# A change to a kernel

A Trainium2 kernel in Tile for eight cores. Each change is traced through the code before it is run; then its result is given, and at the end why.

## The inputs

From the reference program:

~~~python
D_MODEL = 1024
BATCH = 1
SEQ = 1024
DEPTH = 1
N_HEADS = 16
HEAD_DIM = 64
ATTN_WIDTH = N_HEADS * HEAD_DIM
KV_LATENT = 128
IDX_HEADS = 8
IDX_DIM = 64
TOPK_MAX = 256
Q_BLOCK = 128
RNN_WIDTH = 1024
RNN_BLOCKS = 16
RNN_BLOCK_DIM = RNN_WIDTH // RNN_BLOCKS
CONV_WIDTH = 4
LRU_C = 8.0
NORM_EPS = 1e-6
SPLITS = (ATTN_WIDTH, KV_LATENT, IDX_HEADS * IDX_DIM, IDX_DIM, IDX_HEADS, ATTN_WIDTH, RNN_WIDTH, RNN_WIDTH, 2 * D_MODEL)
IN_WIDTH = sum(SPLITS)
kernel_name = 'hybrid_dsa_rglru_gated_block'
_drawn_inputs = setup_float32
def setup_float32(seed: int = 0) -> dict:
    key = jax.random.key(0)
    ks = jax.random.split(key, 24)
    f32 = jnp.float32
    def nrm(k, shape, scale):
        return jax.random.normal(k, shape, f32) * scale
    u = jax.random.uniform(ks[20], (DEPTH, RNN_WIDTH), f32, minval=0.9, maxval=0.999)
    return {
        'x': jax.random.normal(ks[0], (BATCH, SEQ, D_MODEL), f32),
        'norm_gain': 1.0 + nrm(ks[1], (DEPTH, D_MODEL), 0.01),
        'w_in': nrm(ks[2], (DEPTH, D_MODEL, IN_WIDTH), D_MODEL ** -0.5),
        'b_merge': nrm(ks[3], (DEPTH, 2 * D_MODEL), 0.01),
        'kv_norm_gain': 1.0 + nrm(ks[4], (DEPTH, KV_LATENT), 0.01),
        'w_uk': nrm(ks[5], (DEPTH, N_HEADS, KV_LATENT, HEAD_DIM), KV_LATENT ** -0.5),
        'w_uv': nrm(ks[6], (DEPTH, N_HEADS, KV_LATENT, HEAD_DIM), KV_LATENT ** -0.5),
        'idx_ln_gain': 1.0 + nrm(ks[7], (DEPTH, IDX_DIM), 0.01),
        'idx_ln_bias': nrm(ks[8], (DEPTH, IDX_DIM), 0.01),
        'w_attn_proj': nrm(ks[9], (DEPTH, ATTN_WIDTH, D_MODEL), ATTN_WIDTH ** -0.5),
        'conv_w': nrm(ks[10], (DEPTH, CONV_WIDTH, RNN_WIDTH), CONV_WIDTH ** -0.5),
        'conv_b': nrm(ks[11], (DEPTH, RNN_WIDTH), 0.01),
        'w_rg_a': nrm(ks[12], (DEPTH, RNN_BLOCKS, RNN_BLOCK_DIM, RNN_BLOCK_DIM), RNN_BLOCK_DIM ** -0.5),
        'b_rg_a': nrm(ks[13], (DEPTH, RNN_WIDTH), 0.01),
        'w_rg_x': nrm(ks[14], (DEPTH, RNN_BLOCKS, RNN_BLOCK_DIM, RNN_BLOCK_DIM), RNN_BLOCK_DIM ** -0.5),
        'b_rg_x': nrm(ks[15], (DEPTH, RNN_WIDTH), 0.01),
        'lru_lambda': jnp.log(u) - jnp.log1p(-u),
        'w_rnn_proj': nrm(ks[16], (DEPTH, RNN_WIDTH, D_MODEL), RNN_WIDTH ** -0.5),
        'w_out': nrm(ks[17], (DEPTH, D_MODEL, D_MODEL), D_MODEL ** -0.5),
        'final_norm_gain': 1.0 + nrm(ks[18], (D_MODEL,), 0.01),
    }
def setup_float32(seed=0):
    import zlib
    import numpy as np
    out = dict(_drawn_inputs(seed))
    spreads = {}
    factors = {'norm_gain': 3.038,
     'b_merge': 25.393,
     'kv_norm_gain': 8.0,
     'idx_ln_gain': 4.535,
     'idx_ln_bias': 6.169,
     'conv_b': 8.0,
     'b_rg_a': 64.0,
     'b_rg_x': 64.0,
     'final_norm_gain': 33.701}
    for name, (base, spread) in spreads.items():
        noise = np.random.default_rng([zlib.crc32(name.encode()), seed]).standard_normal(out[name].shape)
        drawn = base * np.exp(spread * noise) if base else spread * noise
        out[name] = __import__('jax').numpy.asarray(drawn.astype(out[name].dtype))
    for name, factor in factors.items():
        out[name] = (out[name] * factor).astype(out[name].dtype)
    return out
def setup_inputs():
    return {k: jnp.asarray(v).astype(jnp.bfloat16) for k, v in setup_float32(0).items()}
~~~

## The kernel

This version passes the check below. Parts that the changes do not touch are left out, as marked.

~~~python
from statistics import NormalDist
import numpy as np
import concourse.bass as bass
import concourse.tile as tile
from concourse import mybir
from concourse.kernels.custom_comms.mesh import (
    tile_mesh_allgather_device,
    tile_mesh_alltoall_device,
)
AF = mybir.ActivationFunctionType
ALU = mybir.AluOpType
AX = mybir.AxisListType
BF = mybir.dt.bfloat16
F32 = mybir.dt.float32
HF = mybir.dt.float16
WSC = 16.0
GROUPS = [list(range(8))]
ALL = ("core_a", "core_b", "hbm")
H = 16
NEG = -1.0e30
KMAX = 256
N_COUNT = 6
CNEG = -1.0e15
OFF_Q, OFF_A, OFF_G, OFF_XR, OFF_GR, OFF_M = 0, 1024, 1736, 2760, 3784, 4808
NA = 712
def input_shard_spec():
    return {
        "conv_w": (None, None, ALL),
        "conv_b": (None, ALL),
        "w_rg_a": (None, ALL, None, None),
        "b_rg_a": (None, ALL),
        "w_rg_x": (None, ALL, None, None),
        "b_rg_x": (None, ALL),
        "lru_lambda": (None, ALL),
    }
def _constants():
    slopes = np.exp2(-8.0 * np.arange(1, H + 1, dtype=np.float64) / H)
    hi = slopes.astype(np.float16)
    aug = np.zeros((128, H + 1024), np.float16)
# ... lines 40 to 54 left out
def kernel(tc, ins, outs):
    nc = tc.nc
    pid = nc.partition_id()
# ... lines 58 to 60 left out
    cdram = nc.inline_tensor(ctab, name="ctab")
    tvdram = nc.inline_tensor(tvtab, name="tvtab")
    from contextlib import ExitStack
    with ExitStack() as es:
        const = es.enter_context(tc.sbuf_pool(name="const", bufs=1))
        wp = es.enter_context(tc.sbuf_pool(name="wp", bufs=1))
        big = es.enter_context(tc.sbuf_pool(name="big", bufs=1))
        wk = es.enter_context(tc.sbuf_pool(name="wk", bufs=2))
        sm = es.enter_context(tc.sbuf_pool(name="sm", bufs=2))
        ps = es.enter_context(tc.psum_pool(name="ps", bufs=2))
        def psA(name):
            return ps.tile([128, 1024], F32, tag="A", bufs=2, name=name)
        def psB(name):
            return ps.tile([128, 512], F32, tag="B", bufs=4, name=name)
        def psT(name, dt=HF):
            return ps.tile([128, 8, 128], dt, tag="B", bufs=4, name=name)
        identf = const.tile([128, 128], F32, name="identf")
        nc.gpsimd.iota(identf[:], pattern=[[1, 128]], base=0, channel_multiplier=-1,
                       allow_small_or_imprecise_dtypes=True)
        nc.scalar.preload_act_table_set("natural_log_exp_and_others")
        rga = const.tile([128, 2, 128], BF, name="rga")
        nc.gpsimd.memset(rga[:], 0.0)
        wA = wp.tile([128, 8, NA], BF, tag="wA", name="wA")
        nc.sync.dma_start(out=wA[:], in_=w_in[:, :, OFF_A:OFF_A + NA])
        xT = big.tile([128, 8, 1024], BF, tag="X16", name="xT")
        for b in range(2):
            nc.sync.dma_start_transpose(out=xT[:, :, 512 * b:512 * b + 512], in_=x[512 * b:512 * b + 512, :])
        xa = []
        for i in range(4):
            t = big.tile([128, 2, 1024], BF, tag=f"p{i}", name=f"xp{i}")
            nc.sync.dma_start(out=t[:], in_=x[256 * i:256 * i + 256, :].rearrange("(a p) n -> p a n", p=128))
            xa += [t[:, 0, :], t[:, 1, :]]
        prow = const.tile([16, 128], BF, name="prow")
        prow2 = const.tile([16, 128], BF, name="prow2")
        nc.scalar.dma_start(out=prow[0:8, :], in_=ins["norm_gain"][0].rearrange("(k p) -> k p", p=128))
        xo = const.tile([128, 1024], BF, name="xo")
        nc.scalar.dma_start(out=xo[0:64, :], in_=x[bass.ds(pid * 64, 64), :])
        nc.scalar.dma_start(out=xo[64:128, :], in_=x[bass.ds(pid * 64 + 512, 64), :])
        gB = const.tile([128, 1024], BF, tag="gB", name="gB")
        nc.scalar.dma_start(out=gB[:], in_=ins["norm_gain"][0].partition_broadcast(128))
        def brow(name, ap, n):
            t = const.tile([128, n], BF, name=name)
            nc.scalar.dma_start(out=t[:], in_=ap.partition_broadcast(128))
            return t
        lngB = brow("lngB", ins["idx_ln_gain"][0], 64)
        lnbB = brow("lnbB", ins["idx_ln_bias"][0], 64)
        kvB = brow("kvB", ins["kv_norm_gain"][0], 128)
        tv = const.tile([128, 4], F32, name="tv")
        nc.gpsimd.dma_start(out=tv[:], in_=tvdram[bass.ds(pid * 128, 128), :])
        tvec = tv[:, 0:1]
        nc.gpsimd.dma_start(out=prow2[0:4, :], in_=ins["conv_w"][0])
        for n, key in enumerate(("conv_b", "b_rg_a", "b_rg_x", "lru_lambda")):
            nc.gpsimd.dma_start(out=prow2[4 + n:5 + n, :], in_=ins[key][0:1, :])
        for n, key in enumerate(("w_rg_a", "w_rg_x")):
            for b in range(2):
                nc.gpsimd.dma_start(out=rga[64 * b:64 * b + 64, n, 64 * b:64 * b + 64], in_=ins[key][0, b])
        aug = const.tile([128, H + 1024], HF, name="aug")
        nc.gpsimd.dma_start(out=aug[:], in_=cdram[:, :])
        bmB = big.tile([1, 2048], BF, tag="f2", name="bmB")
        nc.gpsimd.dma_start(out=bmB[:], in_=ins["b_merge"][0:1, :])
        wR = wp.tile([128, 2, 8, 128], BF, name="wR")
        nc.sync.dma_start(out=wR[:, 0], in_=w_in[:, :, bass.ds(pid * 128 + OFF_XR, 128)])
        nc.sync.dma_start(out=wR[:, 1], in_=w_in[:, :, bass.ds(pid * 128 + OFF_GR, 128)])
        augL = const.tile([128, H, 64], HF, name="augL")
        nc.gpsimd.tensor_copy(augL[:], aug[:, 0:H].unsqueeze(2).to_broadcast([128, H, 64]))
        identb = const.tile([128, 128], BF, name="identb")
        with tc.high_priority():
            nc.vector.tensor_scalar(out=identb[:], in0=identf[:], scalar1=0.0, scalar2=None, op0=ALU.is_equal)
        ident = const.tile([128, 128], HF, name="ident")
        with tc.high_priority():
            nc.vector.tensor_scalar(out=ident[:], in0=identf[:], scalar1=0.0, scalar2=None, op0=ALU.is_equal)
        nc.vector.tensor_scalar(out=identf[:], in0=identf[:], scalar1=0.0, scalar2=None, op0=ALU.is_equal)
        eps = const.tile([128, 2], F32, name="eps")
        nc.vector.memset(eps[:, 0:1], 1e-6)
        nc.vector.memset(eps[:, 1:2], 1e-30)
        junk = big.tile([128, 1024], HF, name="junk")
        def rsq(out, in_, n, scale=1.0):
            t = sm.tile([128, 16], F32, tag="powt", name="powt")
            nc.scalar.activation(out=t[:, :n], in_=in_, func=AF.Ln, scale=scale, bias=eps[:, 0:1])
            nc.scalar.activation(out=out, in_=t[:, :n], func=AF.Exp, scale=-0.5)
        def rms_rows(src, name):
            ss = sm.tile([128, 1], F32, tag="ss", name=name + "ss")
            nc.scalar.activation(out=junk[:], in_=src, func=AF.Square, accum_out=ss[:])
            rs = sm.tile([128, 1], F32, tag="rs", name=name + "rs")
            rsq(rs[:], ss[:], 1, 1.0 / 1024)
            return rs
        cols = const.tile([128, 16], F32, name="cols")
        ppt = ps.tile([128, 8], BF, tag="A", name="ppt")
        nc.tensor.transpose(ppt[:], prow[0:8, :], identb[0:8, 0:8])
        nc.vector.tensor_copy(cols[:, 0:8], ppt[:])
        gk = const.tile([128, 8], F32, name="gk")
        nc.vector.tensor_scalar(out=gk[:], in0=cols[:, 0:8], scalar1=WSC, scalar2=None, op0=ALU.mult)
        rs_o = rms_rows(xo[:], "o")
        xn_o = big.tile([128, 1024], F32, tag="f4", name="xn_o")
        nc.vector.scalar_tensor_tensor(out=xn_o[:], in0=xo[:], scalar=rs_o[:, 0:1], in1=gB[:],
                                       op0=ALU.mult, op1=ALU.mult)
        xn_h = big.tile([128, 1024], HF, tag="b0", name="xn_h")
        nc.vector.tensor_copy(xn_h[:], xn_o[:])
        xn_l = big.tile([128, 1024], HF, tag="b1", name="xn_l")
        nc.vector.tensor_tensor(out=xn_l[:], in0=xn_o[:], in1=xn_h[:], op=ALU.subtract)
        wkv = wp.tile([128, 8, 256], HF, tag="wkv", name="wkv")
        wk32 = big.tile([128, 8, 64], F32, tag="f3", name="wk32")
        gkB = gk[:].unsqueeze(2)
        nc.gpsimd.tensor_tensor(out=wk32[:], in0=wA[:, :, 640:704], in1=gkB.to_broadcast([128, 8, 64]), op=ALU.mult)
        nc.gpsimd.tensor_tensor(out=wkv[:, :, 0:128], in0=wA[:, :, 0:128], in1=gkB.to_broadcast([128, 8, 128]),
                                op=ALU.mult)
        wkm = sm.tile([128, 8], F32, tag="wkm", name="wkm")
        nc.vector.tensor_reduce(out=wkm[:], in_=wk32[:], axis=AX.X, op=ALU.add)
        nc.vector.tensor_scalar(out=wkm[:], in0=wkm[:], scalar1=-1.0 / 64, scalar2=None, op0=ALU.mult)
        nc.vector.tensor_tensor(out=wk32[:], in0=wk32[:], in1=wkm[:].unsqueeze(2).to_broadcast([128, 8, 64]), op=ALU.add)
        nc.scalar.copy(wkv[:, :, 128:192], wk32[:])
        nc.vector.tensor_tensor(out=wkv[:, :, 192:256], in0=wk32[:], in1=wkv[:, :, 128:192], op=ALU.subtract)
        def own_T(src, name, copy):
            t = const.tile([128, 8, 128], HF, tag=name, name=name)
            pt = ps.tile([128, 8, 128], HF, tag="A", name="pt" + name)
            for k in range(8):
                nc.tensor.transpose(pt[:, k, :], src[:, k * 128:(k + 1) * 128], ident[:])
            copy(t[:], pt[:])
            return t
        xoT = own_T(xn_h, "xoT", nc.scalar.copy)
        xoTl = own_T(xn_l, "xoTl", nc.vector.tensor_copy)
        c_nat = const.tile([128, 8, 128], HF, name="c_nat")
        kn = big.tile([128, 8, 2, 2, 64], HF, tag="b2", name="kn")
        ssx = const.tile([128, 8], F32, name="ssx")
        ssz = const.tile([128, 8, 3], F32, name="ssz")
        rck = const.tile([128, 8, 2], F32, name="rck")
        kT = [const.tile([128, 1024], HF, tag=f"kT{n}", name=f"kT{n}") for n in range(2)]
        cT = const.tile([128, 1024], HF, name="cT")
        def keys_mm(b):
            pzs = []
            for i in range(4 * b, 4 * b + 4):
                if i % 2:
                    nc.vector.scalar_tensor_tensor(out=junk2[:], in0=xa[i], scalar=1.0, in1=xa[i], op0=ALU.mult,
                                                   op1=ALU.mult, accum_out=ssx[:, i:i + 1])
                else:
                    nc.scalar.activation(out=junk[:], in_=xa[i], func=AF.Square, accum_out=ssx[:, i:i + 1])
            for j in range(2):
                pz = ps.tile([128, 2, 192], F32, tag="B", bufs=4, name=f"pz{b}{j}")
                for n in range(2):
                    i = 4 * b + 2 * j + n
                    for k in range(8):
                        st = xT[:, k, i * 128:(i + 1) * 128]
                        nc.tensor.matmul(pz[:, n, :], st, wkv[:, k, 0:192], start=k == 0, stop=False)
                        nc.tensor.matmul(pz[:, n, 128:192], st, wkv[:, k, 192:256], start=False, stop=k == 7)
                sq = wk.tile([128, 2, 192], F32, tag="rl", bufs=3, name=f"sq{b}{j}")
                nc.scalar.activation(out=sq[:], in_=pz[:], func=AF.Square)
                i0 = 4 * b + 2 * j
                nc.vector.tensor_reduce(out=ssz[:, i0:i0 + 2, :], in_=sq[:].rearrange("p a (b c) -> p a b c", c=64),
                                        axis=AX.X, op=ALU.add)
                pzs.append(pz)
            return pzs
        def keys(b, pzs):
            sl = slice(4 * b, 4 * b + 4)
            ez = sm.tile([128, 4], F32, tag="ez", name=f"ez{b}")
            nc.vector.tensor_scalar(out=ez[:], in0=ssx[:, sl], scalar1=WSC * WSC * 1e-6 / 1024,
                                    scalar2=WSC * WSC * 1e-12, op0=ALU.mult, op1=ALU.add)
            mz = sm.tile([128, 4, 2], F32, tag="mz", name=f"mz{b}")
# ... lines 218 to 224 left out
            k32 = sm.tile([128, 4, 64], F32, tag="k32", name=f"k32{b}")
# ... lines 226 to 235 left out
            ptk = ps.tile([128, 2, 4, 128], HF, tag="A", name=f"ptk{b}")
# ... lines 237 to 242 left out
        def latents(b, pzs):
            for j in range(2):
                for n in range(2):
                    i = 4 * b + 2 * j + n
                    nc.vector.scalar_tensor_tensor(out=c_nat[:, i, :], in0=pzs[j][:, n, 0:128],
                                                   scalar=rck[:, i, 0:1], in1=kvB[:], op0=ALU.mult, op1=ALU.mult)
            ptc = ps.tile([128, 4, 128], HF, tag="A", name=f"ptc{b}")
            for j in range(4):
                nc.tensor.transpose(ptc[:, j, :], c_nat[:, 4 * b + j, :], ident[:])
            nc.scalar.copy(cT[:, 512 * b:512 * b + 512], ptc[:].rearrange("p a b -> p (a b)"))
        cbias = big.tile([128, 1024], F32, tag="f5", name="cbias")
        sio = big.tile([128, 1024], F32, tag="f1", name="sio")
        nc.gpsimd.iota(sio[:], pattern=[[1, 1024]], base=0, channel_multiplier=0,
                       allow_small_or_imprecise_dtypes=True)
        nc.gpsimd.tensor_scalar(out=cbias[:], in0=sio[:], scalar1=tvec, scalar2=CNEG,
                                op0=ALU.is_gt, op1=ALU.mult)
        nc.gpsimd.tensor_scalar(out=sio[:], in0=sio[:], scalar1=-1e-9, scalar2=None, op0=ALU.mult)
        nc.gpsimd.tensor_tensor(out=cbias[:], in0=cbias[:], in1=sio[:], op=ALU.add)
        sc = const.tile([128, 1024], F32, name="sc")
        def scores(hf):
            sl = slice(512 * hf, 512 * hf + 512)
            for j in range(8):
                o, m = 64 * (j % 2), j // 2
                pr = psB(f"pr{j}{hf}")
                nc.tensor.matmul(pr[:], qih[o:o + 64, m, :], kT[0][o:o + 64, sl], start=True, stop=False)
                nc.tensor.matmul(pr[:], qih[o:o + 64, m, :], kT[1][o:o + 64, sl], start=False, stop=False)
                nc.tensor.matmul(pr[:], qil[o:o + 64, m, :], kT[0][o:o + 64, sl], start=False, stop=True)
                rl = wk.tile([128, 512], F32, tag="rs", bufs=2, name=f"rl{j}{hf}")
                nc.scalar.activation(out=rl[:], in_=pr[:], func=AF.Relu)
                nc.vector.scalar_tensor_tensor(out=sc[:, sl], in0=rl[:], scalar=wi[:, j:j + 1],
                                               in1=(sc if j else cbias)[:, sl], op0=ALU.mult, op1=ALU.add)
        W = {}
        def wload(name, src):
            t = wp.tile([128, 8, 1024], BF, tag="W", bufs=4, name=name)
            nc.sync.dma_start(out=t[:], in_=src)
            W[name] = t
        wuk = wp.tile([128, 16, 64], BF, name="wuk")
# ... lines 280 to 282 left out
        wuv = wp.tile([128, 16, 64], BF, name="wuv")
# ... lines 284 to 286 left out
        fgB = const.tile([128, 1024], BF, tag="gB", name="fgB")
        nc.sync.dma_start(out=fgB[:], in_=ins["final_norm_gain"][:].partition_broadcast(128))
        ones = const.tile([1, 128], BF, name="ones")
        nc.gpsimd.memset(ones[:], 1.0)
        onesm = const.tile([128, 128], HF, name="onesm")
        nc.gpsimd.memset(onesm[:], 1.0)
        io8 = const.tile([128, 8], F32, name="io8")
        nc.gpsimd.iota(io8[:], pattern=[[1, 8]], base=0, channel_multiplier=0,
                       allow_small_or_imprecise_dtypes=True)
        lowm = const.tile([128, 1], F32, name="lowm")
        nc.gpsimd.memset(lowm[:], CNEG * 0.1)
        ppt2 = ps.tile([128, 8], BF, tag="A", name="ppt2")
        nc.tensor.transpose(ppt2[:], prow2[0:8, :], identb[0:8, 0:8])
        nc.vector.tensor_copy(cols[:, 8:16], ppt2[:])
        wRs = wp.tile([128, 2, 8, 128], HF, name="wRs")
# ... lines 302 to 304 left out
        junk2 = wk.tile([128, 1024], BF, tag="rl", bufs=3, name="junk2")
# ... lines 306 to 312 left out
        qih = const.tile([128, 4, 128], HF, name="qih")
        qil = const.tile([128, 4, 128], HF, name="qil")
# ... lines 315 to 320 left out
        wi = const.tile([128, 8], F32, name="wi")
# ... lines 322 to 326 left out
        S = const.tile([128, 4], F32, name="S")
        M = const.tile([128, 2], F32, name="M")
        sgn = const.tile([128, 4], F32, name="sgn")
        nc.gpsimd.memset(sgn[:, 0:2], 1.0)
        nc.gpsimd.memset(sgn[:, 2:4], -1.0)
        thr = const.tile([128, 4], F32, name="thr")
        nc.gpsimd.memset(thr[:, 0:2], float(KMAX))
        nc.gpsimd.memset(thr[:, 2:4], 0.5 - KMAX)
        bst = const.tile([128, 6], F32, name="bst")
        mv = const.tile([128, 2], F32, name="mv")
        sd = const.tile([128, 1], F32, name="sd")
        slp = const.tile([128, 1], F32, name="slp")
# ... lines 339 to 353 left out
        junkf = big.tile([128, 1024], F32, tag="f4", name="junkf")
        for it in range(N_COUNT):
            nc.vector.tensor_scalar(out=junkf[:], in0=sc[:], scalar1=M[:, 0:1], scalar2=None, op0=ALU.is_ge,
                                    op1=ALU.add, accum_out=M[:, 1:2])
            mk = sm.tile([128, 4], mybir.dt.uint32, tag="mk", name=f"mk{it}")
# ... lines 359 to 364 left out
            if it == 0:
                dm = sm.tile([128, 1], F32, tag="dm", name="dm")
# ... lines 367 to 369 left out
            else:
                D = sm.tile([128, 2], F32, tag="D", name=f"D{it}")
                q_ = sm.tile([128, 1], F32, tag="q_", name=f"q_{it}")
# ... lines 373 to 378 left out
        few = const.tile([128, 1], mybir.dt.uint32, name="few")
        nc.vector.tensor_copy(few[:], tv[:, 3:4])
        zero = const.tile([128, 1], F32, name="zero")
        nc.vector.memset(zero[:], 0.0)
        E = const.tile([128, 2], F32, name="E")
        nc.vector.tensor_scalar(out=E[:, 0:1], in0=S[:, 1:2], scalar1=-float(KMAX), scalar2=None, op0=ALU.add)
        nc.vector.tensor_scalar(out=E[:, 1:2], in0=S[:, 3:4], scalar1=-1.0, scalar2=KMAX - 1.0, op0=ALU.mult, op1=ALU.add)
        isl = const.tile([128, 1], mybir.dt.uint32, name="isl")
        nc.vector.tensor_tensor(out=isl[:], in0=E[:, 0:1], in1=E[:, 1:2], op=ALU.is_le)
        sg_ = const.tile([128, 1], F32, name="sg_")
# ... lines 389 to 392 left out
        dv = big.tile([128, 1024], F32, tag="f5", name="dv")
# ... lines 394 to 396 left out
        v8 = const.tile([128, 8], F32, name="v8")
        nc.vector.max(v8[:], dv[:])
        oh = const.tile([128, 8], F32, name="oh")
        nc.vector.tensor_scalar(out=E[:, 1:2], in0=E[:, 1:2], scalar1=7.0, scalar2=None, op0=ALU.min)
        nc.vector.scalar_tensor_tensor(out=oh[:], in0=io8[:], scalar=E[:, 1:2], in1=v8[:], op0=ALU.is_equal, op1=ALU.mult)
        tau = const.tile([128, 1], F32, name="tau")
# ... lines 403 to 405 left out
        mk01 = big.tile([128, 1024], HF, tag="b0", name="mk01")
        nc.vector.tensor_scalar(out=mk01[:], in0=sc[:], scalar1=S[:, 2:3], scalar2=tau[:, 0:1],
                                op0=ALU.subtract, op1=ALU.is_lt)
        late = wp.tile([128, 8 * NA], HF, tag="wA", name="late")
        olT = late[:, 0:2048].rearrange("p (a b) -> p a b", a=H)
        xc = late[:, 2048:3072]
        sg = late[:, 3072:4096]
        og = late[:, 4096:5120]
        ukT = const.tile([128, 8, 128], HF, name="ukT")
        pt = psT("pt_uk", BF)
# ... lines 416 to 418 left out
        qT = const.tile([128, 8, 128], HF, tag="xoTl", name="qT")
# ... lines 420 to 427 left out
        ql = const.tile([128, 2, H, 64], HF, name="ql")
# ... lines 429 to 439 left out
        nsp = const.tile([128, 2], F32, name="nsp")
        ab = sm.tile([128, 1], F32, tag="ab", name="ab")
# ... lines 442 to 444 left out
        rl_ = sm.tile([128, 1], F32, tag="rl_", name="rl_")
# ... lines 446 to 449 left out
        hb = const.tile([128, 2], F32, name="hb")
        nc.vector.tensor_scalar(out=hb[:], in0=cols[:, 13:15], scalar1=0.5, scalar2=None, op0=ALU.mult)
        dcw = const.tile([128, 4, 128], HF, name="dcw")
        nc.gpsimd.tensor_tensor(out=dcw[:], in0=ident[:].unsqueeze(1).to_broadcast([128, 4, 128]),
                                in1=cols[:, 8:12].unsqueeze(2).to_broadcast([128, 4, 128]), op=ALU.mult)
        rsx = const.tile([128, 8], F32, name="rsx")
        rsq(rsx[:], ssx[:], 8, 1.0 / 1024)
        dr = big.tile([128, 8, 128], HF, tag="b2", name="dr")
# ... lines 458 to 462 left out
        rB = big.tile([128, 1024], F32, tag="f3", name="rB")
        nc.scalar.copy(rB[:], prb[:])
        xr = big.tile([128, 1028], HF, tag="p1", name="xr")
        nc.gpsimd.memset(xr[:, 0:4], 0.0)
        gr = big.tile([128, 1024], F32, tag="p2", name="gr")
        for n, dst in enumerate((xr[:, 4:1028], gr[:])):
# ... lines 469 to 473 left out
            ev = big.tile([128, 1024], F32, tag=f"f{n}", name=f"ev{n}")
# ... lines 475 to 477 left out
        for hf in range(2):
# ... lines 479 to 482 left out
        tr = big.tile([128, 1024], F32, tag="f0", name="tr")
        ti = big.tile([128, 1024], F32, tag="f1", name="ti")
        for n, dst in enumerate((tr, ti)):
# ... lines 486 to 490 left out
        av = big.tile([128, 1024], F32, tag="f2", name="av")
        nc.scalar.activation(out=av[:], in_=tr[:], func=AF.Exp, scale=nsp[:, 0:1], bias=nsp[:, 0:1])
        tl = big.tile([128, 1024], F32, tag="f3", name="tl")
        nc.scalar.activation(out=tl[:], in_=tr[:], func=AF.Tanh, scale=nsp[:, 1:2], bias=nsp[:, 1:2])
        tg = big.tile([128, 1024], F32, tag="p3", name="tg")
# ... lines 496 to 503 left out
        for hf in range(2):
# ... lines 505 to 507 left out
            th = big.tile([128, 512], F32, tag=f"b{hf}", name=f"thg{hf}")
            nc.scalar.activation(out=th[:], in_=pg[:], func=AF.Tanh, scale=0.5)
            nc.vector.scalar_tensor_tensor(out=sg[:, hf * 512:(hf + 1) * 512], in0=th[:], scalar=1.0, in1=pg[:],
                                           op0=ALU.add, op1=ALU.mult)
        gm = wp.tile([128, 2048], HF, tag="wkv", name="gm")
        for hf in range(4):
            pg = psB(f"pm{hf}")
            nc.tensor.matmul(pg[:], ones[:], bmB[:, hf * 512:(hf + 1) * 512], start=True, stop=False)
            wm = W["m0"] if hf < 2 else W["m1"]
            for k in range(8):
                nc.tensor.matmul(pg[:], xoT[:, k, :], wm[:, k, (hf % 2) * 512:(hf % 2 + 1) * 512],
                                 start=False, stop=k == 7)
            nc.scalar.activation(out=gm[:, hf * 512:(hf + 1) * 512], in_=pg[:], func=AF.Tanh, scale=0.5)
        wload("ap", ins["w_attn_proj"][0].rearrange("(k p) n -> p k n", p=128))
        wload("rp", ins["w_rnn_proj"][0].rearrange("(k p) n -> p k n", p=128))
        wload("wo", ins["w_out"][0].rearrange("(k p) n -> p k n", p=128))
        nc.scalar.preload_act_table_set("natural_log_exp_and_others")
        nc.scalar.activation(out=tl[:], in_=tl[:], func=AF.Ln, bias=eps[:, 1:2])
# ... lines 526 to 529 left out
        hg = big.tile([128, 8, 2, 64], HF, tag="p1", name="hg")
        for hf in range(2):
# ... lines 532 to 534 left out
        hgo = const.tile([128, 8, 128], HF, tag="kT0", name="hgo")
        tile_mesh_alltoall_device(tc, hgo[:], hg[:].rearrange("p a b c -> p a (b c)"), replica_groups=GROUPS)
        sel = const.tile([128, 2, 2, 64], HF, name="sel")
        nc.gpsimd.tensor_copy(sel[:, 0], ident[:, 0:64].unsqueeze(1).to_broadcast([128, 2, 64]))
        nc.gpsimd.tensor_copy(sel[:, 1], ident[:, 64:128].unsqueeze(1).to_broadcast([128, 2, 64]))
        mA = big.tile([128, 512], F32, tag="b1", name="mA")
        mB = big.tile([128, 1024], F32, tag="p0", name="mB")
# ... lines 542 to 545 left out
        for hf in range(2):
# ... lines 547 to 549 left out
        sums = const.tile([128, 4, 2, 2], F32, name="sums")
        nmax = const.tile([128, 4, 2, 2], F32, name="nmax")
        rsum = const.tile([128, 4, 4], F32, name="rsum")
        pT2 = big.tile([128, 2, 12, 2, 128], HF, tag="X16", name="pT2")
        ogT = const.tile([128, 8, 128], HF, tag="kT1", name="ogT")
        nlm = [0]
        def logits(pl, hf, h, col, half, grp):
            a = 32 * grp
            nc.tensor.matmul(pl[:, hf * 512:hf * 512 + 512],
                             augL[a:a + 2, h:h + 2, :].rearrange("p a b -> p (a b)"),
                             aug[a:a + 2, H + col:H + col + 512], start=True, stop=False)
        def products(pl, hf, h, col, half):
            nc.tensor.matmul(pl[:, hf * 512:hf * 512 + 512], ql[:, half, h:h + 2, :].rearrange("p a b -> p (a b)"),
                             cT[:, col:col + 512], start=False, stop=True)
        def softmax_part(pl, lo_, n, mask, g, half, u, lm, p):
            nc.vector.tensor_tensor_reduce(out=lm[:, lo_:lo_ + n], in0=pl[:, lo_:lo_ + n], in1=mask, scale=-1.0,
                                           scalar=3.0e38, op0=ALU.add, op1=ALU.min,
                                           accum_out=nmax[:, g, half, u:u + 1])
            nc.scalar.activation(out=p[:, lo_:lo_ + n], in_=lm[:, lo_:lo_ + n], func=AF.Exp, scale=-1.0,
                                 bias=nmax[:, g, half, u:u + 1], accum_out=sums[:, g, half, u:u + 1])
        def new_lm(name):
            nlm[0] += 1
            return (big.tile([128, 1024], F32, tag=f"f{4 + nlm[0] % 2}", name="lm" + name),
                    wk.tile([128, 1024], HF, tag="rl", bufs=3, name="p" + name))
        def attend(g):
            pT = pT2[:, g % 2]
            for n in range(3):
                pl = psA(f"lg{g}{n}")
                lm, p = new_lm(f"{g}{n}")
                r = 2 * (n % 2)
                if n == 0:
                    for u in range(2):
                        logits(pl, u, 4 * g + 2 * u, 0, 0, r + u)
                    for u in range(2):
                        products(pl, u, 4 * g + 2 * u, 0, 0)
                    for u in range(2):
                        softmax_part(pl, 512 * u, 512, mA[:], g, 0, u, lm, p)
                else:
                    h = 4 * g + 2 * (n - 1)
                    for hf in range(2):
                        logits(pl, hf, h, 512 * hf, 1, r + hf)
                    for hf in range(2):
                        products(pl, hf, h, 512 * hf, 1)
                    softmax_part(pl, 0, 1024, mB[:], g, 1, n - 1, lm, p)
                pt = psT(f"ptp{g}{n}")
                for b in range(8):
                    nc.tensor.transpose(pt[:, b, :], p[:, b * 128:(b + 1) * 128], ident[:])
                if n == 0:
                    dst, src = pT[:, 0:4], pt[:].rearrange("p (u b) t -> p b u t", u=2)
                else:
                    dst, src = pT[:, 4:12, n - 1], pt[:]
                if n == 1:
                    nc.scalar.copy(dst, src)
                else:
                    nc.vector.tensor_copy(dst, src)
            po = psB(f"po{g}")
            for b in range(4):
                nc.tensor.matmul(po[:, 0:256], c_nat[:, b, :], pT[:, b].rearrange("p a b -> p (a b)"),
                                 start=b == 0, stop=b == 3)
            for b in range(8):
                nc.tensor.matmul(po[:, 256:512], c_nat[:, b, :], pT[:, 4 + b].rearrange("p a b -> p (a b)"),
                                 start=b == 0, stop=b == 7)
            nc.scalar.copy(olT[:, 4 * g:4 * g + 4, :].rearrange("p h (a t) -> p a h t", a=2),
                           po[:].rearrange("p (a h t) -> p a h t", a=2, h=4))
            pr = ps.tile([128, 2, 2], F32, tag="B", bufs=4, name=f"prs{g}")
            for half in range(2):
                for h2 in range(2):
                    nc.tensor.matmul(pr[64 * half:64 * half + 64, :, h2], identf[:, 64 * h2:64 * h2 + 64],
                                     sums[:, g, half, :], start=True, stop=True)
            nc.vector.reciprocal(rsum[:, g], pr[:].rearrange("p a b -> p (a b)"))
            sl = slice(256 * g, 256 * g + 256)
            sgr = sm.tile([128, 4, 64], F32, tag="k32", name=f"sgr{g}")
            nc.gpsimd.tensor_tensor(out=sgr[:], in0=sg[:, sl].rearrange("p (h d) -> p h d", h=4),
                                    in1=rsum[:, g].unsqueeze(2).to_broadcast([128, 4, 64]), op=ALU.mult)
            pov = ps.tile([128, 256], F32, tag="B", bufs=4, name=f"pov{g}")
            for m in range(4):
                nc.tensor.matmul(pov[:, m * 64:m * 64 + 64], olT[:, 4 * g + m, :], wuv[:, 4 * g + m, :],
                                 start=True, stop=True)
            nc.vector.tensor_tensor(out=og[:, sl], in0=pov[:], in1=sgr[:].rearrange("p h d -> p (h d)"), op=ALU.mult)
            pt = ps.tile([128, 2, 128], HF, tag="B", bufs=4, name=f"pto{g}")
            for m in range(2):
                nc.tensor.transpose(pt[:, m, :], og[:, 256 * g + 128 * m:256 * g + 128 * m + 128], ident[:])
            nc.vector.tensor_copy(ogT[:, 2 * g:2 * g + 2, :], pt[:])
        for g in range(3):
            attend(g)
        yr = big.tile([128, 1024], F32, tag="f1", name="yr")
        py = psA("pyr")
        for k in range(8):
            for hf in range(2):
                nc.tensor.matmul(py[:, hf * 512:(hf + 1) * 512], hgo[:, k, :], W["rp"][:, k, hf * 512:(hf + 1) * 512],
                                 start=k == 0, stop=k == 7)
        nc.vector.scalar_tensor_tensor(out=yr[:], in0=gm[:, 1024:2048], scalar=1.0, in1=py[:], op0=ALU.add, op1=ALU.mult)
        attend(3)
        py = psA("pya")
        for k in range(8):
            for hf in range(2):
                nc.tensor.matmul(py[:, hf * 512:(hf + 1) * 512], ogT[:, k, :], W["ap"][:, k, hf * 512:(hf + 1) * 512],
                                 start=k == 0, stop=k == 7)
        ya = big.tile([128, 1024], F32, tag="f2", name="ya")
        mixed = big.tile([128, 1024], HF, tag="b0", name="mixed")
        mxT = big.tile([128, 8, 128], HF, tag="b1", name="mxT")
        for hf in range(2):
            sl = slice(512 * hf, 512 * hf + 512)
            nc.vector.scalar_tensor_tensor(out=ya[:, sl], in0=gm[:, sl], scalar=1.0, in1=py[:, sl],
                                           op0=ALU.add, op1=ALU.mult)
            nc.vector.scalar_tensor_tensor(out=mixed[:, sl], in0=yr[:, sl], scalar=0.5, in1=ya[:, sl],
                                           op0=ALU.mult, op1=ALU.add)
            pt = ps.tile([128, 4, 128], HF, tag="B", bufs=4, name=f"ptm{hf}")
# ... lines 658 to 665 left out
        xf = big.tile([128, 1024], F32, tag="f3", name="xf")
        ssf = const.tile([128, 3], F32, name="ssf")
        for hf in range(2):
            sl = slice(512 * hf, 512 * hf + 512)
            nc.vector.scalar_tensor_tensor(out=xf[:, sl], in0=pf[:, sl], scalar=0.25, in1=xo[:, sl],
                                           op0=ALU.mult, op1=ALU.add)
            nc.scalar.activation(out=junk[:, sl], in_=xf[:, sl], func=AF.Square, accum_out=ssf[:, hf:hf + 1])
        nc.vector.tensor_tensor(out=ssf[:, 2:3], in0=ssf[:, 0:1], in1=ssf[:, 1:2], op=ALU.add)
        rf = const.tile([128, 1], F32, name="rf")
        rsq(rf[:], ssf[:, 2:3], 1, 1.0 / 1024)
        yo = big.tile([128, 2, 512], BF, tag="b0", name="yo")
        every = [wp.tile([128, 8, 512], BF, tag="W", bufs=4, name=f"every{hf}") for hf in range(2)]
        for hf in range(2):
            sl = slice(512 * hf, 512 * hf + 512)
            nc.vector.scalar_tensor_tensor(out=yo[:, hf], in0=xf[:, sl], scalar=rf[:, 0:1], in1=fgB[:, sl],
                                           op0=ALU.mult, op1=ALU.mult)
        with tc.collective(replica_groups=GROUPS, shared_outs=[e[:] for e in every], sems=2) as cc:
# ... lines 683 to 688 left out
        for hf in range(2):
# ... lines 690 to 692 left out
~~~

## The check

Each version is built for the chip and then run in the instruction-level simulator with its race detector on. The run must end, and the outputs must be finite and agree with the reference within bounds. A version can fail by a data race, a semaphore race, a deadlock, NaN or inf, wrong values, a read of memory that it has not written, or a refusal by the build. The simulator fills memory that was never written with NaN and refuses most reads of bytes that still belong to an earlier tile. Tile gives a tile its slot at its first write; tiles of one tag take their slots in the order in which the code first writes them, while other ready work may be reordered; a deadlock over slots is found when the kernel is built. The race detector takes semaphore waits and drains, with what follows from them, as order. Queue order serves between TensorE's matmuls and transposes, except in the row-tile case below; on another engine it does not order a compute instruction's write after an earlier compute instruction's read, whatever the distance. It also counts as data races, when nothing orders them, two engines on one PSUM bank and 32-partition quadrant, reads included; two matmuls from different row tiles of one tiling mode into one bank and quadrant; and two Pool instructions in which different Q7 cores both read or both write the same 16 partitions, the cores being counted from each operand's start partition. A wait on an engine's compute instruction covers its earlier compute instructions. Most reads of SBUF or PSUM bytes last written under another tensor's name are refused, padding included.

## Change 1, to the kernel above

~~~diff
--- before.py
+++ after.py
@@ -19,7 +19,7 @@
 H = 16
 NEG = -1.0e30
 KMAX = 256
-N_COUNT = 6
+N_COUNT = 5
 CNEG = -1.0e15
 OFF_Q, OFF_A, OFF_G, OFF_XR, OFF_GR, OFF_M = 0, 1024, 1736, 2760, 3784, 4808
 NA = 712
@@ -82,6 +82,9 @@
         nc.gpsimd.memset(rga[:], 0.0)
         wA = wp.tile([128, 8, NA], BF, tag="wA", name="wA")
         nc.sync.dma_start(out=wA[:], in_=w_in[:, :, OFF_A:OFF_A + NA])
+        xo = const.tile([128, 1024], BF, name="xo")
+        nc.sync.dma_start(out=xo[0:64, :], in_=x[bass.ds(pid * 64, 64), :])
+        nc.sync.dma_start(out=xo[64:128, :], in_=x[bass.ds(pid * 64 + 512, 64), :])
         xT = big.tile([128, 8, 1024], BF, tag="X16", name="xT")
         for b in range(2):
             nc.sync.dma_start_transpose(out=xT[:, :, 512 * b:512 * b + 512], in_=x[512 * b:512 * b + 512, :])
@@ -93,9 +96,6 @@
         prow = const.tile([16, 128], BF, name="prow")
         prow2 = const.tile([16, 128], BF, name="prow2")
         nc.scalar.dma_start(out=prow[0:8, :], in_=ins["norm_gain"][0].rearrange("(k p) -> k p", p=128))
-        xo = const.tile([128, 1024], BF, name="xo")
-        nc.scalar.dma_start(out=xo[0:64, :], in_=x[bass.ds(pid * 64, 64), :])
-        nc.scalar.dma_start(out=xo[64:128, :], in_=x[bass.ds(pid * 64 + 512, 64), :])
         gB = const.tile([128, 1024], BF, tag="gB", name="gB")
         nc.scalar.dma_start(out=gB[:], in_=ins["norm_gain"][0].partition_broadcast(128))
         def brow(name, ap, n):
@@ -111,18 +111,16 @@
         nc.gpsimd.dma_start(out=prow2[0:4, :], in_=ins["conv_w"][0])
         for n, key in enumerate(("conv_b", "b_rg_a", "b_rg_x", "lru_lambda")):
             nc.gpsimd.dma_start(out=prow2[4 + n:5 + n, :], in_=ins[key][0:1, :])
-        for n, key in enumerate(("w_rg_a", "w_rg_x")):
-            for b in range(2):
-                nc.gpsimd.dma_start(out=rga[64 * b:64 * b + 64, n, 64 * b:64 * b + 64], in_=ins[key][0, b])
-        aug = const.tile([128, H + 1024], HF, name="aug")
-        nc.gpsimd.dma_start(out=aug[:], in_=cdram[:, :])
-        bmB = big.tile([1, 2048], BF, tag="f2", name="bmB")
-        nc.gpsimd.dma_start(out=bmB[:], in_=ins["b_merge"][0:1, :])
         wR = wp.tile([128, 2, 8, 128], BF, name="wR")
         nc.sync.dma_start(out=wR[:, 0], in_=w_in[:, :, bass.ds(pid * 128 + OFF_XR, 128)])
         nc.sync.dma_start(out=wR[:, 1], in_=w_in[:, :, bass.ds(pid * 128 + OFF_GR, 128)])
-        augL = const.tile([128, H, 64], HF, name="augL")
-        nc.gpsimd.tensor_copy(augL[:], aug[:, 0:H].unsqueeze(2).to_broadcast([128, H, 64]))
+        for n, key in enumerate(("w_rg_a", "w_rg_x")):
+            for b in range(2):
+                nc.sync.dma_start(out=rga[64 * b:64 * b + 64, n, 64 * b:64 * b + 64], in_=ins[key][0, b])
+        aug = const.tile([128, H + 1024], HF, name="aug")
+        nc.sync.dma_start(out=aug[:], in_=cdram[:, :])
+        bmB = big.tile([1, 2048], BF, tag="f2", name="bmB")
+        nc.sync.dma_start(out=bmB[:], in_=ins["b_merge"][0:1, :])
         identb = const.tile([128, 128], BF, name="identb")
         with tc.high_priority():
             nc.vector.tensor_scalar(out=identb[:], in0=identf[:], scalar1=0.0, scalar2=None, op0=ALU.is_equal)
@@ -150,6 +148,18 @@
         nc.vector.tensor_copy(cols[:, 0:8], ppt[:])
         gk = const.tile([128, 8], F32, name="gk")
         nc.vector.tensor_scalar(out=gk[:], in0=cols[:, 0:8], scalar1=WSC, scalar2=None, op0=ALU.mult)
+        wkv = wp.tile([128, 8, 256], HF, tag="wkv", name="wkv")
+        wk32 = big.tile([128, 8, 64], F32, tag="f3", name="wk32")
+        gkB = gk[:].unsqueeze(2)
+        nc.vector.tensor_tensor(out=wk32[:], in0=wA[:, :, 640:704], in1=gkB.to_broadcast([128, 8, 64]), op=ALU.mult)
+        wkm = sm.tile([128, 8], F32, tag="wkm", name="wkm")
+        nc.vector.tensor_reduce(out=wkm[:], in_=wk32[:], axis=AX.X, op=ALU.add)
+        nc.vector.tensor_scalar(out=wkm[:], in0=wkm[:], scalar1=-1.0 / 64, scalar2=None, op0=ALU.mult)
+        nc.vector.tensor_tensor(out=wk32[:], in0=wk32[:], in1=wkm[:].unsqueeze(2).to_broadcast([128, 8, 64]), op=ALU.add)
+        nc.scalar.copy(wkv[:, :, 128:192], wk32[:])
+        nc.vector.tensor_tensor(out=wkv[:, :, 192:256], in0=wk32[:], in1=wkv[:, :, 128:192], op=ALU.subtract)
+        nc.gpsimd.tensor_tensor(out=wkv[:, :, 0:128], in0=wA[:, :, 0:128], in1=gkB.to_broadcast([128, 8, 128]),
+                                op=ALU.mult)
         rs_o = rms_rows(xo[:], "o")
         xn_o = big.tile([128, 1024], F32, tag="f4", name="xn_o")
         nc.vector.scalar_tensor_tensor(out=xn_o[:], in0=xo[:], scalar=rs_o[:, 0:1], in1=gB[:],
@@ -158,18 +168,6 @@
         nc.vector.tensor_copy(xn_h[:], xn_o[:])
         xn_l = big.tile([128, 1024], HF, tag="b1", name="xn_l")
         nc.vector.tensor_tensor(out=xn_l[:], in0=xn_o[:], in1=xn_h[:], op=ALU.subtract)
-        wkv = wp.tile([128, 8, 256], HF, tag="wkv", name="wkv")
-        wk32 = big.tile([128, 8, 64], F32, tag="f3", name="wk32")
-        gkB = gk[:].unsqueeze(2)
-        nc.gpsimd.tensor_tensor(out=wk32[:], in0=wA[:, :, 640:704], in1=gkB.to_broadcast([128, 8, 64]), op=ALU.mult)
-        nc.gpsimd.tensor_tensor(out=wkv[:, :, 0:128], in0=wA[:, :, 0:128], in1=gkB.to_broadcast([128, 8, 128]),
-                                op=ALU.mult)
-        wkm = sm.tile([128, 8], F32, tag="wkm", name="wkm")
-        nc.vector.tensor_reduce(out=wkm[:], in_=wk32[:], axis=AX.X, op=ALU.add)
-        nc.vector.tensor_scalar(out=wkm[:], in0=wkm[:], scalar1=-1.0 / 64, scalar2=None, op0=ALU.mult)
-        nc.vector.tensor_tensor(out=wk32[:], in0=wk32[:], in1=wkm[:].unsqueeze(2).to_broadcast([128, 8, 64]), op=ALU.add)
-        nc.scalar.copy(wkv[:, :, 128:192], wk32[:])
-        nc.vector.tensor_tensor(out=wkv[:, :, 192:256], in0=wk32[:], in1=wkv[:, :, 128:192], op=ALU.subtract)
         def own_T(src, name, copy):
             t = const.tile([128, 8, 128], HF, tag=name, name=name)
             pt = ps.tile([128, 8, 128], HF, tag="A", name="pt" + name)
@@ -189,7 +187,7 @@
         def keys_mm(b):
             pzs = []
             for i in range(4 * b, 4 * b + 4):
-                if i % 2:
+                if i % 4 == 3:
                     nc.vector.scalar_tensor_tensor(out=junk2[:], in0=xa[i], scalar=1.0, in1=xa[i], op0=ALU.mult,
                                                    op1=ALU.mult, accum_out=ssx[:, i:i + 1])
                 else:
@@ -250,6 +248,8 @@
             for j in range(4):
                 nc.tensor.transpose(ptc[:, j, :], c_nat[:, 4 * b + j, :], ident[:])
             nc.scalar.copy(cT[:, 512 * b:512 * b + 512], ptc[:].rearrange("p a b -> p (a b)"))
+        augL = const.tile([128, H, 64], HF, name="augL")
+        nc.gpsimd.tensor_copy(augL[:], aug[:, 0:H].unsqueeze(2).to_broadcast([128, H, 64]))
         cbias = big.tile([128, 1024], F32, tag="f5", name="cbias")
         sio = big.tile([128, 1024], F32, tag="f1", name="sio")
         nc.gpsimd.iota(sio[:], pattern=[[1, 1024]], base=0, channel_multiplier=0,
@@ -293,6 +293,8 @@
         io8 = const.tile([128, 8], F32, name="io8")
         nc.gpsimd.iota(io8[:], pattern=[[1, 8]], base=0, channel_multiplier=0,
                        allow_small_or_imprecise_dtypes=True)
+        nhalf = const.tile([128, 1], F32, name="nhalf")
+        nc.gpsimd.memset(nhalf[:], -0.5)
         lowm = const.tile([128, 1], F32, name="lowm")
         nc.gpsimd.memset(lowm[:], CNEG * 0.1)
         ppt2 = ps.tile([128, 8], BF, tag="A", name="ppt2")
@@ -510,7 +512,7 @@
             nc.vector.scalar_tensor_tensor(out=sg[:, hf * 512:(hf + 1) * 512], in0=th[:], scalar=1.0, in1=pg[:],
                                            op0=ALU.add, op1=ALU.mult)
         gm = wp.tile([128, 2048], HF, tag="wkv", name="gm")
-        for hf in range(4):
+        def merge_gate(hf):
             pg = psB(f"pm{hf}")
             nc.tensor.matmul(pg[:], ones[:], bmB[:, hf * 512:(hf + 1) * 512], start=True, stop=False)
             wm = W["m0"] if hf < 2 else W["m1"]
@@ -521,7 +523,7 @@
         wload("ap", ins["w_attn_proj"][0].rearrange("(k p) n -> p k n", p=128))
         wload("rp", ins["w_rnn_proj"][0].rearrange("(k p) n -> p k n", p=128))
         wload("wo", ins["w_out"][0].rearrange("(k p) n -> p k n", p=128))
-        nc.scalar.preload_act_table_set("natural_log_exp_and_others")
+        merge_gate(2)
         nc.scalar.activation(out=tl[:], in_=tl[:], func=AF.Ln, bias=eps[:, 1:2])
         nc.scalar.activation(out=tl[:], in_=tl[:], func=AF.Exp, scale=0.5)
         nc.gpsimd.tensor_tensor(out=ti[:], in0=ti[:], in1=tl[:], op=ALU.mult)
@@ -571,37 +573,47 @@
             nlm[0] += 1
             return (big.tile([128, 1024], F32, tag=f"f{4 + nlm[0] % 2}", name="lm" + name),
                     wk.tile([128, 1024], HF, tag="rl", bufs=3, name="p" + name))
-        def attend(g):
+        live = {}
+        def LG(n):
+            g, c = divmod(n, 3)
+            pl = psA(f"lg{n}")
+            r = 2 * (n % 2)
+            if c == 0:
+                args = [(u, 4 * g + 2 * u, 0, 0) for u in range(2)]
+            else:
+                args = [(hf, 4 * g + 2 * (c - 1), 512 * hf, 1) for hf in range(2)]
+            for hf, h, col, half in args:
+                logits(pl, hf, h, col, half, r + hf)
+            for hf, h, col, half in args:
+                products(pl, hf, h, col, half)
+            live["pl", n] = pl
+        def SM(n):
+            g, c = divmod(n, 3)
+            pl = live.pop(("pl", n))
+            lm, p = new_lm(f"{n}")
+            if c == 0:
+                for u in range(2):
+                    softmax_part(pl, 512 * u, 512, mA[:], g, 0, u, lm, p)
+            else:
+                softmax_part(pl, 0, 1024, mB[:], g, 1, c - 1, lm, p)
+            live["p", n] = p
+        def TR(n):
+            p = live.pop(("p", n))
+            pt = psT(f"ptp{n}")
+            for b in range(8):
+                nc.tensor.transpose(pt[:, b, :], p[:, b * 128:(b + 1) * 128], ident[:])
+            live["pt", n] = pt
+        def EV(n):
+            g, c = divmod(n, 3)
             pT = pT2[:, g % 2]
-            for n in range(3):
-                pl = psA(f"lg{g}{n}")
-                lm, p = new_lm(f"{g}{n}")
-                r = 2 * (n % 2)
-                if n == 0:
-                    for u in range(2):
-                        logits(pl, u, 4 * g + 2 * u, 0, 0, r + u)
-                    for u in range(2):
-                        products(pl, u, 4 * g + 2 * u, 0, 0)
-                    for u in range(2):
-                        softmax_part(pl, 512 * u, 512, mA[:], g, 0, u, lm, p)
-                else:
-                    h = 4 * g + 2 * (n - 1)
-                    for hf in range(2):
-                        logits(pl, hf, h, 512 * hf, 1, r + hf)
-                    for hf in range(2):
-                        products(pl, hf, h, 512 * hf, 1)
-                    softmax_part(pl, 0, 1024, mB[:], g, 1, n - 1, lm, p)
-                pt = psT(f"ptp{g}{n}")
-                for b in range(8):
-                    nc.tensor.transpose(pt[:, b, :], p[:, b * 128:(b + 1) * 128], ident[:])
-                if n == 0:
-                    dst, src = pT[:, 0:4], pt[:].rearrange("p (u b) t -> p b u t", u=2)
-                else:
-                    dst, src = pT[:, 4:12, n - 1], pt[:]
-                if n == 1:
-                    nc.scalar.copy(dst, src)
-                else:
-                    nc.vector.tensor_copy(dst, src)
+            pt = live.pop(("pt", n))
+            if c == 0:
+                dst, src = pT[:, 0:4], pt[:].rearrange("p (u b) t -> p b u t", u=2)
+            else:
+                dst, src = pT[:, 4:12, c - 1], pt[:]
+            (nc.scalar.copy if c == 1 else nc.vector.tensor_copy)(dst, src)
+        def PV(g):
+            pT = pT2[:, g % 2]
             po = psB(f"po{g}")
             for b in range(4):
                 nc.tensor.matmul(po[:, 0:256], c_nat[:, b, :], pT[:, b].rearrange("p a b -> p (a b)"),
@@ -611,40 +623,70 @@
                                  start=b == 0, stop=b == 7)
             nc.scalar.copy(olT[:, 4 * g:4 * g + 4, :].rearrange("p h (a t) -> p a h t", a=2),
                            po[:].rearrange("p (a h t) -> p a h t", a=2, h=4))
+        def SUMS(g):
             pr = ps.tile([128, 2, 2], F32, tag="B", bufs=4, name=f"prs{g}")
             for half in range(2):
                 for h2 in range(2):
                     nc.tensor.matmul(pr[64 * half:64 * half + 64, :, h2], identf[:, 64 * h2:64 * h2 + 64],
                                      sums[:, g, half, :], start=True, stop=True)
             nc.vector.reciprocal(rsum[:, g], pr[:].rearrange("p a b -> p (a b)"))
-            sl = slice(256 * g, 256 * g + 256)
             sgr = sm.tile([128, 4, 64], F32, tag="k32", name=f"sgr{g}")
-            nc.gpsimd.tensor_tensor(out=sgr[:], in0=sg[:, sl].rearrange("p (h d) -> p h d", h=4),
+            nc.gpsimd.tensor_tensor(out=sgr[:], in0=sg[:, 256 * g:256 * g + 256].rearrange("p (h d) -> p h d", h=4),
                                     in1=rsum[:, g].unsqueeze(2).to_broadcast([128, 4, 64]), op=ALU.mult)
+            live["sgr", g] = sgr
+        def UV(g):
             pov = ps.tile([128, 256], F32, tag="B", bufs=4, name=f"pov{g}")
             for m in range(4):
                 nc.tensor.matmul(pov[:, m * 64:m * 64 + 64], olT[:, 4 * g + m, :], wuv[:, 4 * g + m, :],
                                  start=True, stop=True)
-            nc.vector.tensor_tensor(out=og[:, sl], in0=pov[:], in1=sgr[:].rearrange("p h d -> p (h d)"), op=ALU.mult)
+            nc.vector.tensor_tensor(out=og[:, 256 * g:256 * g + 256], in0=pov[:],
+                                    in1=live.pop(("sgr", g))[:].rearrange("p h d -> p (h d)"), op=ALU.mult)
+        def OT(g):
             pt = ps.tile([128, 2, 128], HF, tag="B", bufs=4, name=f"pto{g}")
             for m in range(2):
                 nc.tensor.transpose(pt[:, m, :], og[:, 256 * g + 128 * m:256 * g + 128 * m + 128], ident[:])
             nc.vector.tensor_copy(ogT[:, 2 * g:2 * g + 2, :], pt[:])
-        for g in range(3):
-            attend(g)
         yr = big.tile([128, 1024], F32, tag="f1", name="yr")
-        py = psA("pyr")
-        for k in range(8):
+        def rnn_proj(hf):
+            sl = slice(512 * hf, 512 * hf + 512)
+            py = psB(f"pyr{hf}")
+            for k in range(8):
+                nc.tensor.matmul(py[:], hgo[:, k, :], W["rp"][:, k, sl], start=k == 0, stop=k == 7)
+            nc.vector.scalar_tensor_tensor(out=yr[:, sl], in0=gm[:, 1024 + 512 * hf:1536 + 512 * hf], scalar=1.0,
+                                           in1=py[:], op0=ALU.add, op1=ALU.mult)
+        pya = []
+        def attn_proj(ks):
+            if not pya:
+                pya.append(psA("pya"))
             for hf in range(2):
-                nc.tensor.matmul(py[:, hf * 512:(hf + 1) * 512], hgo[:, k, :], W["rp"][:, k, hf * 512:(hf + 1) * 512],
-                                 start=k == 0, stop=k == 7)
-        nc.vector.scalar_tensor_tensor(out=yr[:], in0=gm[:, 1024:2048], scalar=1.0, in1=py[:], op0=ALU.add, op1=ALU.mult)
-        attend(3)
-        py = psA("pya")
-        for k in range(8):
-            for hf in range(2):
-                nc.tensor.matmul(py[:, hf * 512:(hf + 1) * 512], ogT[:, k, :], W["ap"][:, k, hf * 512:(hf + 1) * 512],
-                                 start=k == 0, stop=k == 7)
+                for k in ks:
+                    nc.tensor.matmul(pya[0][:, hf * 512:(hf + 1) * 512], ogT[:, k, :],
+                                     W["ap"][:, k, hf * 512:(hf + 1) * 512], start=k == 0, stop=k == 7)
+        fill = {2: lambda: merge_gate(0), 4: lambda: merge_gate(1), 6: lambda: merge_gate(3),
+                8: lambda: rnn_proj(0), 10: lambda: rnn_proj(1), 12: lambda: attn_proj(range(0, 6))}
+        ET = mybir.EngineType
+        with tc.manual_schedule(engines={ET.PE, ET.DVE, ET.Activation}):
+            LG(0)
+            for n in range(17):
+                if n + 1 < 12:
+                    LG(n + 1)
+                if n < 12:
+                    SM(n)
+                if 1 <= n <= 12:
+                    TR(n - 1)
+                if n in fill:
+                    fill[n]()
+                if 2 <= n <= 13:
+                    EV(n - 2)
+                if n >= 4 and n % 3 == 1 and n <= 13:
+                    SUMS((n - 4) // 3)
+                    PV((n - 4) // 3)
+                if n >= 5 and n % 3 == 2 and n <= 14:
+                    UV((n - 5) // 3)
+                if n >= 6 and n % 3 == 0 and n <= 15:
+                    OT((n - 6) // 3)
+        attn_proj(range(6, 8))
+        py = pya[0]
         ya = big.tile([128, 1024], F32, tag="f2", name="ya")
         mixed = big.tile([128, 1024], HF, tag="b0", name="mixed")
         mxT = big.tile([128, 8, 128], HF, tag="b1", name="mxT")
@@ -672,7 +714,8 @@
             nc.scalar.activation(out=junk[:, sl], in_=xf[:, sl], func=AF.Square, accum_out=ssf[:, hf:hf + 1])
         nc.vector.tensor_tensor(out=ssf[:, 2:3], in0=ssf[:, 0:1], in1=ssf[:, 1:2], op=ALU.add)
         rf = const.tile([128, 1], F32, name="rf")
-        rsq(rf[:], ssf[:, 2:3], 1, 1.0 / 1024)
+        nc.gpsimd.tensor_scalar(out=ssf[:, 2:3], in0=ssf[:, 2:3], scalar1=1.0 / 1024, scalar2=1e-6, op0=ALU.mult, op1=ALU.add)
+        nc.gpsimd.tensor_tensor(out=rf[:], in0=ssf[:, 2:3], in1=nhalf[:], op=ALU.pow)
         yo = big.tile([128, 2, 512], BF, tag="b0", name="yo")
         every = [wp.tile([128, 8, 512], BF, tag="W", bufs=4, name=f"every{hf}") for hf in range(2)]
         for hf in range(2):
~~~

### Trace

1. Hunks, in order.
- `N_COUNT` goes from 6 to 5.
- The `xo` loads, and those of `rga`, `aug` and `bmB`, move to the sync queue.
- The `augL` copy moves later, before `cbias`.
- The `wkv`/`wk32` block moves ahead of `rms_rows`; `wk32` goes from Pool to Vector.
- `keys_mm` gives Vector only i = 3 and 7 (`junk2`, tag "rl").
- `nhalf` [128,1] is added.
- The merge gate becomes `merge_gate(hf)` (tag "B"). Call 2 stays in place; 0, 1 and 3 go into the attention. One table preload goes.
- `attend` is split into LG, SM, TR, EV, PV, SUMS, UV and OT, run by a 17-trip loop under `tc.manual_schedule`.
- `pyr` moves from tag "A" to two "B" tiles. `pya` is accumulated in two calls.
- The last `rsq` becomes two Pool instructions.

2. `N_COUNT = 5`. The loop runs it = 0..4, and the first trip still takes the `it == 0` branch. The count of search steps affects how tightly S brackets 256. The finish `nc.vector.max(v8[:], dv[:])` resolves eight candidates, with `E` clipped at 7. Is one fewer step enough on these inputs? The printed lines cannot settle it, and parts of the loop are left out. A small value risk stays open.

3. Moved loads. The `rga` memset precedes its four DMAs in the code and Tile orders the overlap. `aug` is loaded before `augL` copies it, and `augL` is first read in LG. `xo` is loaded before `rms_rows(xo[:], "o")`. These close.

4. `wkv` block. `gk` is written directly above it and `wA` at the start. `wk32` is written on Vector, then reduced, then shifted; columns 128:192 are copied by ScalarE before 192:256 subtracts them. All 256 columns are written. All operands are SBUF, and tag f3 has `wk32` first as before. No fault.

5. `keys_mm`. For b=0, i = 0,1,2 go to ScalarE and i = 3 to Vector. Each writes its own `ssx[:, i:i+1]`, so all eight columns are written. `junk2` is still first written ahead of the first `sq` of tag "rl". Closed by the `else` branch, which takes every other i.

6. Slots of "A". LG(0) and LG(1) fill both. LG(2) at n=1 needs pl0, whose reader SM(0) stands at n=0. LG(n+1) in general needs SM(n-1), one trip earlier. `pya` comes at n=12, after SM(11) at n=11. No cycle.

7. Slots of "B" (4). n=1: ptp0. n=2: ptp1, pm0, then EV(0). n=3: ptp2, EV(1). n=4: ptp3, pm1, EV(2), prs0, po0. By TR(4) at n=5, pm1, prs0 and po0 have their readers already in the code, so only ptp3 is live. A free slot is always reachable; for its data EV(3) depends on TR(3) alone. This closes for the first and middle trips, and the tail only has fewer tiles.

8. Row tiles. `r = 2 * (n % 2)` gives groups 0,1 or 2,3, the same four starts (0, 32, 64, 96) as before. The two halves of one LG go to different banks. A reuse of the bank passes through SM's read. No collision arises here.

9. Does `bmB` hold tag f2 too long? `av` (f2, bufs=1) is written earlier in the code than merge_gate(0), (1) and (3), which read `bmB`. So the `Exp` into `av` must wait for merge_gate(3), at n=6 of the PE order. `av` presumably feeds `hg`, and `hgo` is read by rnn_proj(0) at n=8, later in that order. The printed data dependences therefore form no cycle, provided that ScalarE may issue the earlier-traced `av` among the block's instructions. Whether `manual_schedule` permits that is not stated. A deadlock is possible here, not shown.

10. `wo` takes a "W" slot that may wait for `m0`, hence for merge_gate(1) at n=4; `W["wo"]` belongs to the output projection after the loop. The earlier loads are left out, but no printed use closes a cycle.

11. Now `ogT`. The writer is OT: `nc.vector.tensor_copy(ogT[:, 2 * g:2 * g + 2, :], pt[:])`, called under `if n >= 6 and n % 3 == 0 and n <= 15: OT((n - 6) // 3)`.
- n=6: g=0, writes k = 0,1.
- n=9: g=1, writes k = 2,3.
- n=12: g=2, writes k = 4,5.
- n=15: g=3, writes k = 6,7.

The reader is `12: lambda: attn_proj(range(0, 6))`, which reads `ogT[:, k, :]` for k = 0..5. Is OT(2) ahead of it? Inside trip 12 the order is SM skipped, TR(11), `fill[n]()`, EV(10), then SUMS and UV skipped (12 % 3 is 0), and last OT(2). The fill stands before OT(2) in the same trip. At that point only k = 0..3 of `ogT` have been written.

12. Could reordering rescue it? The dependences are tracked in traced order: a read traced before a write makes the write wait for the read. OT(2)'s copy is thus a write after the matmuls of k = 4 and 5. Besides, the block holds PE to code order, with OT(2)'s transposes after these matmuls. No schedule puts the new data first.

13. What lies in those bytes? `ogT` has tag "kT1" in `const` (bufs=1), whose earlier tile is `kT[1]`, [128,1024] fp16, the same 2048 bytes per partition. `ogT` gets the slot at OT(0)'s write. Columns 512:768 then still hold index keys last written under the name `kT1`. The matmul reads bytes belonging to an earlier tile, which the check refuses before values are compared.

14. The remaining places. attn_proj(range(6,8)) follows the loop, after OT(3) at n=15, so it is ordered. `start=k == 0` opens each bank in the first call, and nothing else takes that "A" slot between the calls. `gm` columns 1024:2048 come from gates 2 and 3 (n=6) before rnn_proj at n=8 and 10; columns 0:1024 come at n=2 and 4. `nhalf` is set before the final `pow`; both Pool operands are SBUF. Whether Pool takes `pow` the Trainium skill does not say.

15. Weighing. The read of `ogT[:, 4:6]` before any write to it is certain on every schedule that the build can emit. The f2 wait of step 9 could stop the build first, but only under an unseen rule of the block; the search count and `pow` are lesser doubts. The forecast is a refused read of another tile's bytes, at the n=12 fill.

Verdict before the run: it reads memory that it has not written, or goes out of bounds (chance of passing: 4 in 100).

### Result

The version read memory that it had not written, or went out of bounds.

~~~text
concourse.bass_interp.WorkerFailure: Worker process crashed during simulation: 1 (exit code 1), 2 (exit code 1), 3 (exit code 1), 4 (exit code 1), 5 (exit code 1), 6 (exit code 1), 7 (exit code 1), 8 (exit code 1)
Worker 1 raised RuntimeError: Attempt to read data for sbuf tensor ogT_1071 (id: 165) accessed memory that's potentially conflicting with
- kT1_234 (line 185, id: 48)
(The other workers' errors are in this exception's `raised`, and on stderr.)
~~~

## Trying a fix

Steps 11 to 13 found this fault. The reader is `ogT_1071` (id 165); the earlier owner of its slot is `kT1_234` (line 185, id 48). The six-column projection must follow `OT(2)`, so its fill moves to trip 13.

~~~diff
--- before.py
+++ after.py
@@ -664,5 +664,5 @@
                                      W["ap"][:, k, hf * 512:(hf + 1) * 512], start=k == 0, stop=k == 7)
         fill = {2: lambda: merge_gate(0), 4: lambda: merge_gate(1), 6: lambda: merge_gate(3),
-                8: lambda: rnn_proj(0), 10: lambda: rnn_proj(1), 12: lambda: attn_proj(range(0, 6))}
+                8: lambda: rnn_proj(0), 10: lambda: rnn_proj(1), 13: lambda: attn_proj(range(0, 6))}
         ET = mybir.EngineType
         with tc.manual_schedule(engines={ET.PE, ET.DVE, ET.Activation}):
~~~

`OT(2)` ends trip 12, so at trip 13 columns 0 to 5 of `ogT` are written; columns 6 and 7 are still read after `OT(3)`. `pya` takes an "A" slot after `SM(11)` and touches no "B" slot. The build already got past slot allocation. What remains is hidden: five search steps, Pool's `pow`, and a race or wrong value later than the refused read. These make a pass likely, not sure. Chance of passing: 80 in 100.

The patched version passed the check.

The pass confirms that key 13 closes the refused read; the patched version was not run on a chip. The patch cures the fault: the matmuls for k = 0 to 5 now follow the copy of OT(2). It gives up the filler's place between TR(11) and EV(10). No other printed place needs mending. The unchanged hunks passed together, so `N_COUNT = 5` and `pow` are not proven alone.

## Why change 1 failed

Dependences follow code order, so a read written ahead of its producer makes the producer wait for it. The order of statements in a trip gives this, and the check refuses most reads of another tile's bytes, this one among them. Before the change, the `ogT` projection stood after `attend(3)`. By the failing version's order a chip would multiply stale keys and give wrong outputs; not run.

The trace in hindsight. The forecast was right. Step 11 decided it, and steps 12 and 13 hold with it: no reordering helps, and the bytes belong to the earlier tile.

Step 1's "Call 2 stays in place" is false: the gate loop stood before the three `wload` lines, and `merge_gate(2)` now stands after `wload("wo", ...)`. Nothing rests on it.

Step 2 (`N_COUNT`), step 9 (the f2 wait under `manual_schedule`), step 10 (the "W" slots) and step 14 (`pow`) left doubts over left-out lines or builder rules. The patched version keeps all four and passes, so none fails the check.

To carry over. When a read is moved into a software-pipelined loop, as the first part of this accumulation was, list the trip at which each slice is written and compare it with the reader's trip. Where both fall in one trip, the statement order inside the trip decides.
